# Rework of the prologue of the QKV projection: instruction pinning, per-tile interleaving of weights and norms, and extra TensorE work while inputs arrive

A Trainium2 kernel in Tile, reviewed for correctness before it was run.

## The reference

~~~python
import jax, jax.numpy as jnp
from jax import lax
import numpy as np
D_MODEL = 1024
BATCH = 1
SEQ = 1024
DEPTH = 2
N_MIXERS = 2
N_ATTN_LAYERS = (DEPTH + N_MIXERS - 1) // N_MIXERS
N_GMLP_LAYERS = DEPTH // N_MIXERS
HEAD_DIM = 64
N_HEADS = D_MODEL // HEAD_DIM
N_KV_HEADS = N_HEADS // 4
KV_GROUP = N_HEADS // N_KV_HEADS
Q_WIDTH = N_HEADS * HEAD_DIM
KV_WIDTH = N_KV_HEADS * HEAD_DIM
QKV_WIDTH = Q_WIDTH + 2 * KV_WIDTH
Q_BLOCK = 128
ROPE_THETA = 10000.0
ROPE_PAIRS_AXIS = HEAD_DIM // 4
GRID_W = 64
GMLP_FFN = 6 * D_MODEL
GMLP_HALF = GMLP_FFN // 2
GMLP_CHUNK = 128
GMLP_GROUPS = 16
GMLP_GROUP_WIDTH = GMLP_HALF // GMLP_GROUPS
MLP_HIDDEN = 4 * D_MODEL
N_MOD = 6
EPS = 1e-6
kernel_name = "hybrid_gqa_gmlp_adaln_encoder"
def rmsnorm(x, g):
    xf = x.astype(jnp.float32)
    y = xf * lax.rsqrt(jnp.mean(xf * xf, axis=-1, keepdims=True) + EPS)
    return (y * g).astype(x.dtype)
def layernorm(x, g, b):
    xf = x.astype(jnp.float32)
    mu = jnp.mean(xf, axis=-1, keepdims=True)
    xc = xf - mu
    y = xc * lax.rsqrt(jnp.mean(xc * xc, axis=-1, keepdims=True) + EPS)
    return (y * g + b).astype(x.dtype)
def modulate(h, shift, scale):
    return h * (1.0 + scale[:, None, :]) + shift[:, None, :]
def axial_rope_tables(seq_len):
    t = jnp.arange(seq_len, dtype=jnp.int32)
    rows = seq_len // GRID_W
    row = (t // GRID_W - rows // 2).astype(jnp.float32)
    col = (t % GRID_W - GRID_W // 2).astype(jnp.float32)
    inv_freq = ROPE_THETA ** (-jnp.arange(ROPE_PAIRS_AXIS, dtype=jnp.float32) / ROPE_PAIRS_AXIS)
    ang = jnp.concatenate([row[:, None] * inv_freq, col[:, None] * inv_freq], axis=-1)
    return jnp.cos(ang), jnp.sin(ang)
def apply_rope(x, cos, sin):
    xp = x.astype(jnp.float32).reshape(*x.shape[:-1], HEAD_DIM // 2, 2)
    x1, x2 = xp[..., 0], xp[..., 1]
    c, s = cos[:, None, :], sin[:, None, :]
    out = jnp.stack([x1 * c - x2 * s, x1 * s + x2 * c], axis=-1)
    return out.reshape(x.shape).astype(x.dtype)
def gqa_attention(h, w_qkv, q_g, k_g, w_o, cos, sin):
    B, T, _ = h.shape
    qkv = h @ w_qkv
    q, k, v = jnp.split(qkv, [Q_WIDTH, Q_WIDTH + KV_WIDTH], axis=-1)
    q = apply_rope(rmsnorm(q.reshape(B, T, N_HEADS, HEAD_DIM), q_g), cos, sin)
    k = apply_rope(rmsnorm(k.reshape(B, T, N_KV_HEADS, HEAD_DIM), k_g), cos, sin)
    v = v.reshape(B, T, N_KV_HEADS, HEAD_DIM)
    n_blocks = T // Q_BLOCK
    qb = q.reshape(B, n_blocks, Q_BLOCK, N_KV_HEADS, KV_GROUP, HEAD_DIM).transpose(1, 0, 2, 3, 4, 5)
    scale = HEAD_DIM ** -0.5
    def one_block(q_blk):
        s = jnp.einsum('bqkgd,bskd->bkgqs', q_blk, k).astype(jnp.float32) * scale
        p = jax.nn.softmax(s, axis=-1).astype(v.dtype)
        return jnp.einsum('bkgqs,bskd->bqkgd', p, v)
    o = lax.map(one_block, qb)
    o = o.transpose(1, 0, 2, 3, 4, 5).reshape(B, T, Q_WIDTH)
    return o @ w_o
def chunked_gmlp(h, w_in, b_in, ln_g, ln_b, w_s, b_s, w_out):
    B, T, _ = h.shape
    z = jax.nn.gelu(h @ w_in + b_in, approximate=False)
    u, v = jnp.split(z, 2, axis=-1)
    v = layernorm(v, ln_g, ln_b)
    v = v.reshape(B, T // GMLP_CHUNK, GMLP_CHUNK, GMLP_GROUPS, GMLP_GROUP_WIDTH)
    v = jnp.einsum('gpq,bnqgc->bnpgc', w_s, v) + b_s.T[None, None, :, :, None]
    v = v.reshape(B, T, GMLP_HALF)
    return (u * v) @ w_out
def sq_relu_mlp(h, w_in, w_out):
    return jnp.square(jax.nn.relu(h @ w_in)) @ w_out
def setup_inputs(seed: int = 0) -> dict:
    key = jax.random.key(seed)
    ks = jax.random.split(key, 20)
    def nrm(k, shape, scale):
        return jax.random.normal(k, shape, jnp.float32) * scale
    return {
        "x": nrm(ks[0], (BATCH, SEQ, D_MODEL), 1.0),
        "c": nrm(ks[1], (BATCH, D_MODEL), 1.0),
        "ada_w": nrm(ks[2], (DEPTH, D_MODEL, N_MOD * D_MODEL), 0.5 * D_MODEL ** -0.5),
        "ada_b": nrm(ks[3], (DEPTH, N_MOD * D_MODEL), 0.01),
        "norm1_g": 1.0 + nrm(ks[4], (DEPTH, D_MODEL), 0.05),
        "norm2_g": 1.0 + nrm(ks[5], (DEPTH, D_MODEL), 0.05),
        "attn_w_qkv": nrm(ks[6], (N_ATTN_LAYERS, D_MODEL, QKV_WIDTH), D_MODEL ** -0.5),
        "attn_q_norm_g": 1.0 + nrm(ks[7], (N_ATTN_LAYERS, HEAD_DIM), 0.05),
        "attn_k_norm_g": 1.0 + nrm(ks[8], (N_ATTN_LAYERS, HEAD_DIM), 0.05),
        "attn_w_o": nrm(ks[9], (N_ATTN_LAYERS, Q_WIDTH, D_MODEL), Q_WIDTH ** -0.5),
        "gmlp_w_in": nrm(ks[10], (N_GMLP_LAYERS, D_MODEL, GMLP_FFN), D_MODEL ** -0.5),
        "gmlp_b_in": nrm(ks[11], (N_GMLP_LAYERS, GMLP_FFN), 0.01),
        "gmlp_ln_g": 1.0 + nrm(ks[12], (N_GMLP_LAYERS, GMLP_HALF), 0.05),
        "gmlp_ln_b": nrm(ks[13], (N_GMLP_LAYERS, GMLP_HALF), 0.01),
        "gmlp_w_s": nrm(ks[14], (N_GMLP_LAYERS, GMLP_GROUPS, GMLP_CHUNK, GMLP_CHUNK), GMLP_CHUNK ** -0.5),
        "gmlp_b_s": 1.0 + nrm(ks[15], (N_GMLP_LAYERS, GMLP_GROUPS, GMLP_CHUNK), 0.05),
        "gmlp_w_out": nrm(ks[16], (N_GMLP_LAYERS, GMLP_HALF, D_MODEL), GMLP_HALF ** -0.5),
        "mlp_w_in": nrm(ks[17], (DEPTH, D_MODEL, MLP_HIDDEN), D_MODEL ** -0.5),
        "mlp_w_out": nrm(ks[18], (DEPTH, MLP_HIDDEN, D_MODEL), MLP_HIDDEN ** -0.5),
    }
def reference(x, c, ada_w, ada_b, norm1_g, norm2_g, attn_w_qkv, attn_q_norm_g,
              attn_k_norm_g, attn_w_o, gmlp_w_in, gmlp_b_in, gmlp_ln_g, gmlp_ln_b,
              gmlp_w_s, gmlp_b_s, gmlp_w_out, mlp_w_in, mlp_w_out):
    cond = jax.nn.silu(c)
    cos, sin = axial_rope_tables(x.shape[1])
    for i in range(DEPTH):
        mod = cond @ ada_w[i] + ada_b[i]
        sh1, sc1, g1, sh2, sc2, g2 = jnp.split(mod, N_MOD, axis=-1)
        h = modulate(rmsnorm(x, norm1_g[i]), sh1, sc1)
        j = i // N_MIXERS
        if i % N_MIXERS == 0:
            y = gqa_attention(h, attn_w_qkv[j], attn_q_norm_g[j], attn_k_norm_g[j],
                              attn_w_o[j], cos, sin)
        else:
            y = chunked_gmlp(h, gmlp_w_in[j], gmlp_b_in[j], gmlp_ln_g[j], gmlp_ln_b[j],
                             gmlp_w_s[j], gmlp_b_s[j], gmlp_w_out[j])
        x = x + g1[:, None, :] * y
        h = modulate(rmsnorm(x, norm2_g[i]), sh2, sc2)
        x = x + g2[:, None, :] * sq_relu_mlp(h, mlp_w_in[i], mlp_w_out[i])
    return x
_drawn_inputs = setup_inputs
def setup_inputs(seed=0):
    import zlib
    import numpy as np
    out = dict(_drawn_inputs(seed))
    spreads = {}
    factors = {'norm1_g': 3.169,
     'attn_q_norm_g': 8.0,
     'attn_k_norm_g': 8.0,
     'gmlp_b_in': 8.0,
     'gmlp_ln_g': 5.684,
     'gmlp_ln_b': 48.039,
     'gmlp_b_s': 5.513}
    for name, (base, spread) in spreads.items():
        noise = np.random.default_rng([zlib.crc32(name.encode()), seed]).standard_normal(out[name].shape)
        drawn = base * np.exp(spread * noise) if base else spread * noise
        out[name] = __import__('jax').numpy.asarray(drawn.astype(out[name].dtype))
    for name, factor in factors.items():
        out[name] = (out[name] * factor).astype(out[name].dtype)
    return out
~~~

## The kernel before

This version passed the check below.

Parts that the change does not touch are left out, as marked.

~~~python
import math
from contextlib import ExitStack
import numpy as np
import concourse.bass as bass
import concourse.tile as tile
from concourse import mybir
from concourse._compat import with_exitstack
from concourse.masks import make_identity
F32 = mybir.dt.float32
F32R = mybir.dt.float32r
AF = mybir.ActivationFunctionType
ALU = mybir.AluOpType
AX = mybir.AxisListType
PSUM = bass.MemoryType.PSUM
P = 128
D = 1024
KT = 8
SEQ = 1024
HALF = 512
NH = 16
NKV = 4
HD = 64
EPS = 1e-6
CB = 512
INS = (
# ... lines 26 to 29 left out
def encoder_kernel(ctx: ExitStack, tc: tile.TileContext, t: dict, out: bass.AP):
    nc = tc.nc
    V, S, G, T = nc.vector, nc.scalar, nc.gpsimd, nc.tensor
    const = ctx.enter_context(tc.tile_pool(name="const", bufs=1))
    small = ctx.enter_context(tc.tile_pool(name="small", bufs=3))
    mem = ctx.enter_context(tc.tile_pool(name="mem", bufs=1))
# ... lines 36 to 41 left out
    pinned = [False]
    def hold(ins):
        if pinned[0]:
            pin(ins)
    def slot(dt=F32, shape=(P, 512)):
        return mem.tile(list(shape), dt, tag="t", name=nm("t"), bufs=SLOTS["t"])
    def xslot(dt=F32):
        return mem.tile([P, 512], dt, tag="x", name=nm("x"), bufs=SLOTS["x"])
    part = {}
    def cut(n):
# ... lines 52 to 54 left out
        part.update(es=es, n=n, pool=es.enter_context(tc.tile_pool(name=nm("part"), bufs=1)))
    def cwide(dt=F32, shape=(1024,)):
        return part["pool"].tile([P] + list(shape), dt, tag="c", name=nm("c"), bufs=4)
    def cslot(dt=F32):
        return part["pool"].tile([P, 512], dt, tag="c", name=nm("c"), bufs=8)
    def wide(tag, dt=F32, shape=(1024,)):
        if tag == "c":
            return cwide(dt, shape)
        return mem.tile([P] + list(shape), dt, tag=tag, name=nm(tag), bufs=SLOTS[tag])
    def f32(ap):
        return ap.bitcast(F32)
    ident = const.tile([P, P], F32, name="ident")
    make_identity(nc, ident)
    identr = const.tile([P, P], F32R, name="identr")
    V.tensor_copy(identr, ident)
    ones = const.tile([P, P], F32, name="ones")
    V.memset(ones, 1.0)
    epst = const.tile([P, 1], F32, name="epst")
    V.memset(epst, EPS)
    mhalf = const.tile([P, 1], F32, name="mhalf")
# ... lines 75 to 100 left out
    mod = const.tile([P, 2, 6, KT], F32, name="mod")
    cols = const.tile([P, 208], F32, name="cols")
# ... lines 103 to 106 left out
    amod = const.tile([P, 2, 2, KT], F32, name="amod")
    ngb = const.tile([P, KT], F32, name="ngb")
    cond = []
    def mod_load(layer, j, k, tag="w", late=True):
        raw = wide(tag)
        ld = nc.sync.dma_start(raw, t["ada"][layer, j * KT + k])
        if tag == "w" and late:
            pin(ld)
        acc = mod[:, layer, j, k : k + 1]
        ins = V.scalar_tensor_tensor(raw, raw, 1.0, cond[0], ALU.mult, ALU.mult, accum_out=acc)
        b = adab[:, layer, j, k : k + 1]
        hold(ins)
        if late:
            pin(ins)
            V.tensor_tensor(acc, acc, b, ALU.add)
        elif j == 0:
            hold(S.activation(acc, acc, AF.Identity, bias=b))
        else:
            hold(V.scalar_tensor_tensor(amod[:, layer, 0, k : k + 1], acc, ng[:, layer, 0, k : k + 1],
                                        ngb[:, k : k + 1], ALU.mult, ALU.add))
    def mod_scale(layer, which, k):
        V.scalar_tensor_tensor(amod[:, layer, which, k : k + 1], mod[:, layer, 3 * which + 1, k : k + 1],
                               1.0, ng[:, layer, which, k : k + 1], ALU.add, ALU.mult)
    pending = [(0, j, k) for j in (2, 4, 3) for k in range(KT)]
    late = [(0, 5, k) for k in range(KT)] + [(1, j, k) for j in (2, 3, 5) for k in range(KT)]
    class Slabs:
        def __init__(self, groups):
            self.load = [(g, dt) for g in groups for dt in range(KT)]
            self.work = list(self.load)
            self.raw, self.acc, self.ends, self.n = {}, {}, [], 0
        def ahead(self, n):
            while self.load and len(self.raw) < n:
# ... lines 139 to 141 left out
        def step(self, bank, go):
# ... lines 143 to 150 left out
            if dt == 0:
                self.acc[g] = wide("s")
                pin(G.tensor_scalar(self.acc[g], raw, condc[:, 0:1], None, ALU.mult))
            else:
                pin(G.tensor_scalar(raw, raw, condc[:, dt : dt + 1], None, ALU.mult))
                pin(G.tensor_tensor(self.acc[g], self.acc[g], raw, ALU.add))
            if dt == KT - 1:
                self.ends.append((self.n + 3, g))
        def end(self, g, bank):
            layer, j = g
            acc = self.acc.pop(g)
            ps = bank("am")[:, :KT]
            for k in range(KT):
                pin(T.matmul(ps[:, k : k + 1], acc[:, k * P : (k + 1) * P], ones[:, 0:1], start=True, stop=True))
            V.tensor_tensor(mod[:, layer, j], ps, adab[:, layer, j], ALU.add)
            if j in (1, 4):
                which = j // 3
                V.scalar_tensor_tensor(amod[:, layer, which], mod[:, layer, j], 1.0, ng[:, layer, which],
                                       ALU.add, ALU.mult)
    slabs = Slabs([(1, 1), (1, 0), (1, 4)])
    def mod_ahead():
# ... lines 172 to 174 left out
        def rest():
            acc = mod[:, layer, j, k : k + 1]
            pin(V.scalar_tensor_tensor(raw, raw, 1.0, cond[0], ALU.mult, ALU.mult, accum_out=acc))
            V.tensor_tensor(acc, acc, adab[:, layer, j, k : k + 1], ALU.add)
            if j in (1, 4):
                mod_scale(layer, j // 3, k)
        return rest
    def mods(n, tag="w"):
        for _ in range(min(n, len(pending))):
            layer, j, k = pending.pop(0)
            mod_load(layer, j, k, tag)
            if j in (1, 4):
                mod_scale(layer, j // 3, k)
    def rsqrt_small(ms, n):
        r = small.tile([P, n], F32, tag="r", name=nm("r"))
        if n <= 8:
            G.tensor_tensor(r, ms, mhalf.broadcast_to([P, n]), ALU.pow)
            return r
        y = small.tile([P, n], F32, tag="y", name=nm("y"), bufs=2)
        S.activation(y, ms, AF.Sqrt)
        V.reciprocal(y, y)
        e = small.tile([P, n], F32, tag="e", name=nm("e"), bufs=2)
        V.scalar_tensor_tensor(e, y, -0.5, y, ALU.mult, ALU.mult)
        V.tensor_tensor(e, e, ms, ALU.mult)
        V.scalar_tensor_tensor(r, e, 1.5, y, ALU.add, ALU.mult)
        return r
    class SquareSum:
        def __init__(self):
            self.acc = None
        def add(self, xk, eng=V):
            sq = slot()
            hold(S.activation(sq, xk, AF.Square))
            if self.acc is None:
                self.acc = sq
            else:
                hold(eng.tensor_tensor(self.acc, self.acc, sq, ALU.add))
    def norm_rstd(sqs, bank):
        return norm_rb(norm_ss(sqs, bank), bank)
    def norm_ss(sqs, bank, wide_dg=False):
        acc = sqs.acc
        ps = bank("ss")[:, :4]
        for j in range(4):
            T.matmul(ps[:, j : j + 1], acc[:, j * P : (j + 1) * P], ones[:, 0:1], start=True, stop=True)
        ms = small.tile([P, 4], F32, tag="ms", name=nm("ms"))
        hold(V.tensor_scalar(ms, ps, 1.0 / D, EPS, ALU.mult, ALU.add))
        r = rsqrt_small(ms, 4)
        dg = slot()
        if wide_dg:
            hold(V.tensor_tensor(dg.rearrange("p (j q) -> p j q", j=4), ident.unsqueeze(1).broadcast_to([P, 4, P]),
                                 r.unsqueeze(2).broadcast_to([P, 4, P]), ALU.mult))
            return dg
        for j in range(4):
            S.activation(dg[:, j * P : (j + 1) * P], ident, AF.Copy, scale=r[:, j : j + 1])
        return dg
    def norm_rb(dg, bank, keep=False):
        ps = bank("rb")
        T.matmul(ps, ones, dg, start=True, stop=True)
        if keep:
            return ps
        rb = slot()
        S.copy(rb, ps)
        return rb
    def norm_u(xk, layer, which, k, rb):
        u = slot()
        hold(V.scalar_tensor_tensor(u, xk, amod[:, layer, which, k : k + 1], rb, ALU.mult, ALU.mult))
        return u
    def norm_hl(u, layer, which, k):
        sh = mod[:, layer, 3 * which, k : k + 1]
        hi = slot(F32R)
        hold(S.activation(hi, u, AF.Identity, bias=sh))
        lo = slot(F32R)
        hold(V.scalar_tensor_tensor(lo, u, sh, f32(hi), ALU.add, ALU.subtract))
        return hi, lo
    def norm_apply(xt, layer, which, rb):
        us, hs = [], []
        for k in range(KT + 1):
            if k < KT:
                us.append(norm_u(xt[k], layer, which, k, rb))
            if k:
                hs.append(norm_hl(us[k - 1], layer, which, k - 1))
        return hs
    def split(src, eng=None):
        hi, lo = slot(F32R), slot(F32R)
        S.copy(hi, src)
        (eng or V).tensor_tensor(lo, src, f32(hi), ALU.subtract)
        return hi, lo
    def norm_h(xk, layer, which, k, rb, eng):
        u = slot()
        eng.tensor_tensor(u, xk, rb, ALU.mult)
        S.activation(u, u, AF.Identity, scale=amod[:, layer, which, k : k + 1],
                     bias=mod[:, layer, 3 * which, k : k + 1])
        return u
    def forms_a(xt, layer, which, rb):
        f = {"raw": {}}
        def step(k):
            if k < KT:
                f["raw"][k] = norm_h(xt[k], layer, which, k, rb, G if k in NA else V)
            if k:
                f[("1" if k < 5 else "2", (k - 1) % 4)] = split(f["raw"][k - 1])
        f["todo"] = [lambda k=k: step(k) for k in range(KT + 1)]
        return f
    def more(f, n=1, left=0):
        while f["todo"] and (n > 0 or (left is not None and len(f["todo"]) > left)):
            f["todo"].pop(0)()
            n -= 1
    def forms_b(f, xt, layer, which, rb, order):
        raw = f.pop("raw")
        src = {q: [None] * 4 for q in "345678"}
        src["4"] = [raw[kt + 4] for kt in range(4)]
        b12, b22, t3 = src["5"], src["3"], src["7"]
        def h(kt):
            b12[kt] = norm_h(xt[kt], layer, which, kt, rb, V)
            b22[kt] = norm_h(xt[kt + 4], layer, which, kt + 4, rb, V)
        def forms(kt):
            if kt == 0:
# ... lines 290 to 293 left out
            t3[kt], t2 = slot(), slot()
            V.tensor_tensor(t3[kt], b22[kt], b12[kt], ALU.subtract)
            V.tensor_tensor(t2, b11, t3[kt], ALU.add)
            f[("6", kt)] = split(t2)
            V.tensor_tensor(b12[kt], b12[kt], b11, ALU.subtract)
            V.tensor_tensor(b21, b21, t2, ALU.subtract)
        def later(q):
            for kt in range(4):
# ... lines 302 to 304 left out
    def winograd(wsrc, npair, f, sink, first=0, hook=None, begin=None):
# ... lines 306 to 328 left out
        def prep(i):
# ... lines 330 to 339 left out
            if q == "6":
                a11, a21, a22 = (half(p, c) for c in ("11", "21", "22"))
                V.tensor_tensor(a21, a21, a22, ALU.add)
                V.tensor_tensor(a11, a21, a11, ALU.subtract)
            elif q == "4":
                a12 = half(p, "12")
                V.tensor_tensor(a12, a12, half(p, "11"), ALU.subtract)
            elif q == "7":
                V.tensor_tensor(src, src, half(p, "11"), ALU.subtract)
            S.copy(hi, src)
            V.tensor_tensor(lo, src, f32(hi), ALU.subtract)
            if q == "3":
                for m in (2 * p, 2 * p + 1):
# ... lines 353 to 355 left out
        def run(q, p):
            hi, lo = sf.pop((q, p))
            ps = (bank_y if q in "257" else bank_x)("w" + q)
            for kt in range(4):
                th, tl = f[(q, kt)]
                a = slice(kt * P, (kt + 1) * P)
                T.matmul(ps, hi[:, a], th, start=kt == 0, stop=False)
                T.matmul(ps, hi[:, a], tl, start=False, stop=False)
                T.matmul(ps, lo[:, a], th, start=False, stop=kt == 3)
            if q == "1":
                c1[p] = cslot()
                S.copy(c1[p], ps)
            elif q == "2":
                c = cslot()
# ... lines 370 to 393 left out
        for i in range(LA):
            prep(i)
        yield
        if begin:
            begin()
# ... lines 399 to 407 left out
    def load_x(hf, k):
        x_ = xslot()
        nc.sync.dma_start(x_, t["xT"][k * P : (k + 1) * P, hf * HALF : (hf + 1) * HALF])
        return x_
    p_x = ctx.enter_context(tc.tile_pool(name="p_x", bufs=4, space=PSUM))
    def bank_x(s, shape=(P, 512), dt=F32):
        return p_x.tile(list(shape), dt, tag="mm", name=nm(s))
    def bank_y(s, shape=(P, 512), dt=F32):
        return p_y.tile(list(shape), dt, tag="mm", name=nm(s))
    rowsum = const.tile([P, 8, NH], F32, name="rowsum")
    es_a = ctx.enter_context(ExitStack())
    ps_s = es_a.enter_context(tc.tile_pool(name="ps_s", bufs=2, space=PSUM))
    def bank_s(s, shape=(P, 512), dt=F32):
        return ps_s.tile([P, SEQ], dt, tag="s", name=nm(s))[: shape[0], : shape[1]]
    qn = {}
    kst = {}
    vt = {}
    deferred = {}
    if True:
        wq = {}
        def qkv_w(cb, kp, eng, keep=False):
            for f in qkv_w_steps(cb, kp, eng, keep):
                pass
        def qkv_w_steps(cb, kp, eng, keep):
            raw = wide("c", F32, (2, CB))
            nc.sync.dma_start(raw, t["wqkv"][cb, kp])
            for i in range(2):
                if not keep:
                    hi, lo = slot(F32R), slot(F32R)
                else:
                    hl = wide("s" if kp < 2 else "w", F32R)
                    hi, lo = hl[:, :CB], hl[:, CB:]
                hold(S.copy(hi, raw[:, i]))
                wq[(cb, 2 * kp + i)] = (hi, lo)
            yield
            for i in range(2):
                hi, lo = wq[(cb, 2 * kp + i)]
                hold(eng.tensor_tensor(lo, raw[:, i], f32(hi), ALU.subtract))
        def qkv_mm(cb, kp, ps, hp, part=(0, 1)):
            for i in part:
                k = 2 * kp + i
                wh, wl = wq[(cb, k)]
                for j in range(4):
                    hh = hp[k][0][:, j * P : (j + 1) * P]
                    hl = hp[k][1][:, j * P : (j + 1) * P]
                    T.matmul(ps[j], hh, wh, start=k == 0, stop=False)
                    T.matmul(ps[j], hh, wl, start=False, stop=False)
                    T.matmul(ps[j], hl, wh, start=False, stop=k == KT - 1)
        def banks(y):
            if not y:
                return [bank_x("qkv") for _ in range(4)]
            r = []
            for _ in range(2):
                b = ps_s.tile([P, SEQ], F32, tag="s", name=nm("qkv"))
                r += [b[:, :512], b[:, 512:]]
            return r
        def k_copies(ps):
            raws = []
            for jj in range(2):
                raw = slot()
                for i in range(2):
                    S.copy(raw[:, i * 256 : (i + 1) * 256], ps[2 * jj + i][:, :256])
                raws.append(raw)
            return raws
        def q_copies(ps):
            raws = []
            for j in range(4):
                raw = slot()
                S.copy(raw, ps[j])
                raws.append(raw)
            return raws
        def values(hf, ps):
            for j in range(4):
                v_ = slot(F32R)
                vv = v_.rearrange("p (g s d) -> p g s d", g=NKV, s=2)
                pv = ps[j][:, 256:].rearrange("p (g d) -> p g d", g=NKV)
                S.copy(vv[:, :, 0], pv)
                pin(V.tensor_tensor(vv[:, :, 1], pv, f32(vv[:, :, 0]), ALU.subtract))
                vt[hf * 4 + j] = v_
        def heads(ap, nt=1):
            return ap.rearrange("p (t h d) -> p t h d", t=nt, d=HD)
        def qk_sums(src):
            ss = small.tile([P, len(src), 8], F32, tag="qss", name=nm("qss"))
            for j in range(len(src)):
                sq = slot()
                S.activation(sq, src[j], AF.Square)
                V.tensor_reduce(ss[:, j], sq.rearrange("p (h d) -> p h d", d=HD), AX.X, ALU.add)
            return ss
        def qk_rope(src, i, tt, nt=1, eng=V, add=None):
            def tab(s, a, n):
                c = rt[i][s][:, tt * HD : (tt + nt) * HD].rearrange("p (t d) -> p t d", t=nt)[:, :, a : a + n]
                return c.unsqueeze(2).broadcast_to([P, nt, 8 // nt, n])
            dst, t2 = slot(), slot()
            xv, tv = heads(src, nt), heads(t2, nt)
            eng.tensor_tensor(heads(dst, nt), xv, tab(0, 0, HD), ALU.mult)
            for a, b in ((0, 32), (32, 0)):
                eng.tensor_tensor(tv[:, :, :, a : a + 32], xv[:, :, :, b : b + 32], tab(1, a, 32), ALU.mult)
            (add or eng).tensor_tensor(dst, dst, t2, ALU.add)
            return dst
        def qk_rstd(ss):
# ... lines 508 to 512 left out
        def qk_scale(dst, r, j):
            h8 = dst.rearrange("p (h d) -> p h d", d=HD)
            G.tensor_tensor(h8, h8, r[:, j * 8 : (j + 1) * 8].unsqueeze(2).broadcast_to([P, 8, HD]), ALU.mult)
        def q_rope(hf, cb, src, r, js, add=None):
            for j in js:
                d = qk_rope(src[j], 0, hf * 4 + j, 1, V, add)
                qk_scale(d, r, j)
                qn[(hf * 4 + j, cb - 1)] = d
        def k_rows(hf, src):
            kd = [qk_rope(src[j], 1, hf * 4 + 2 * j, 2) for j in range(2)]
            r = qk_rstd(qk_sums(src))
            for j in range(2):
                qk_scale(kd[j], r, j)
            return kd
        def k_split(kd):
            kk = []
            for j in range(4):
                kh, kl = slot(F32R), slot(F32R)
                src = heads(kd[j // 2], 2)[:, j % 2].unsqueeze(2).broadcast_to([P, NKV, 2, HD])
                hv = kh.rearrange("p (g s d) -> p g s d", g=NKV, s=2)
                S.copy(hv, src)
                V.tensor_tensor(kl.rearrange("p (g s d) -> p g s d", g=NKV, s=2), src, f32(hv), ALU.subtract)
                kk.append((kh, kl))
            return kk
        def kstacks(hf, kk, bank):
            for g in range(NKV):
                for s in range(2):
                    pt = bank("kt", dt=F32R)
                    for j in range(4):
                        T.transpose(pt[:, j * P : (j + 1) * P], kk[j][s][:, g * P : (g + 1) * P], identr)
                    d_ = xslot(F32R)
                    S.copy(d_, f32(pt))
                    kst[(g, hf, s)] = d_
        row = wide("c")
        nc.sync.dma_start(row[0:1, :], t["cond"])
        S.activation(row[0:1, :], row[0:1, :], AF.Silu)
        xs = [load_x(0, k) for k in range(KT)]
        cond[:] = [wide("s")]
        cps = []
        for i in range(2):
            cps.append(bank_x("cb"))
            T.matmul(cps[i], ones[0:1, :], row[0:1, i * 512 : (i + 1) * 512], start=True, stop=True)
        nc.sync.dma_start(cols, t["cols"])
        sq0, sq1 = SquareSum(), SquareSum()
        pinned[0] = True
        for k in range(KT):
            sq0.add(xs[k])
        for i in range(2):
            hold(S.copy(cond[0][:, i * 512 : (i + 1) * 512], cps[i]))
        hold(S.activation(condc, condc, AF.Silu))
        hold(V.scalar_tensor_tensor(ngb, adab[:, 0, 1], 1.0, ng[:, 0, 0], ALU.add, ALU.mult))
        mod_load(0, 1, 0, "w", False)
        rbp = norm_ss(sq0, bank_x, True)
        w00 = qkv_w_steps(0, 0, V, True)
        next(w00)
        mod_load(0, 0, 0, "w", False)
        rbp = norm_rb(rbp, bank_x, True)
        u0 = norm_u(xs[0], 0, 0, 0, rbp)
        for _ in w00:
            pass
        hs = [norm_hl(u0, 0, 0, 0)]
        rb = slot()
        hold(S.copy(rb, rbp))
        for j in (1, 0):
            mod_load(0, j, 1, "w", False)
        hs.append(norm_hl(norm_u(xs[1], 0, 0, 1, rb), 0, 0, 1))
        def first_h(kp):
            pinned[0] = kp == 1
            if kp == 0:
                return
            us = []
            tag = "w" if kp < SW else "c"
            for i in range(2):
                mod_load(0, 1, 2 * kp + i, tag, False)
                mod_load(0, 0, 2 * kp + i, tag, False)
                if i == 0:
                    qkv_w(0, kp, V, True)
            for k in (2 * kp, 2 * kp + 1):
                us.append(norm_u(xs[k], 0, 0, k, rb))
            for i in range(2):
                hs.append(norm_hl(us[i], 0, 0, 2 * kp + i))
            pinned[0] = False
        rt = []
        def tables_load():
            cs = [slot(), slot()]
            nc.sync.dma_start(cs[0], t["rope"][0])
            nc.sync.dma_start(cs[1], t["rope"][1])
            gb = xslot()
            for i in range(2):
                for s in range(2):
                    nc.sync.dma_start(gb[:, (2 * i + s) * HD : (2 * i + s + 1) * HD],
                                      t["qkg"][i, s : s + 1].broadcast_to([P, HD]))
            return cs, gb
        def tables(cs, gb):
            for i in range(2):
                row = []
                for s in range(2):
                    r_ = slot()
                    g_ = gb[:, (2 * i + s) * HD : (2 * i + s + 1) * HD]
                    V.scalar_tensor_tensor(
                        r_.rearrange("p (a d) -> p a d", d=HD),
                        cs[s].rearrange("p (a d) -> p a d", d=HD),
                        0.125 if i == 0 else 1.0,
                        g_.unsqueeze(1).broadcast_to([P, 8, HD]), ALU.mult, ALU.mult)
                    row.append(r_)
                rt.append(row)
        pk, pq = banks(True), banks(False)
        for cb, kp in ((0, 0), (1, 0), (0, 1), (1, 1), (0, 2), (0, 3), (1, 2), (1, 3)):
            if cb == 0:
                first_h(kp)
            else:
                qkv_w(1, kp, V if kp else G)
            if (cb, kp) == TL:
                raw_tables = tables_load()
            if (cb, kp) == (1, 2):
                rk = k_copies(pk)
                values(0, pk)
                qkv_w(2, 0, G)
            if (cb, kp) == (1, 3):
                tables(*raw_tables)
                kd = k_rows(0, rk)
            qkv_mm(cb, kp, pq if cb else pk, hs)
        xs1 = [load_x(1, k) for k in range(KT)]
        ps = banks(True)
        qkv_w(2, 1, V)
        qkv_mm(2, 0, ps, hs)
        r1 = q_copies(pq)
        for k in range(3):
            sq1.add(xs1[k])
        rr = q_sums(r1)
        qkv_w(2, 2, V)
        qkv_mm(2, 1, ps, hs)
        for k in range(3, 6):
            sq1.add(xs1[k])
        qkv_w(2, 3, V)
        for k in range(6, KT):
            sq1.add(xs1[k])
        qkv_mm(2, 2, ps, hs)
        rb1 = norm_rstd(sq1, bank_x)
        hs1 = norm_apply(xs1, 0, 0, rb1)
        qkv_mm(2, 3, ps, hs)
        pk = banks(False)
        qkv_mm(0, 0, pk, hs1)
        rr2 = q_sums(ps)
        q_rope(0, 2, ps, rr2, (0, 1), G)
        qkv_mm(0, 1, pk, hs1)
        q_rope(0, 2, ps, rr2, (2, 3), G)
        qkv_mm(0, 2, pk, hs1)
        qkv_w(2, 0, V, True)
        kk = k_split(kd)
        qkv_mm(0, 3, pk, hs1)
        rk = k_copies(pk)
        values(1, pk)
        pq = banks(True)
        qkv_mm(1, 0, pq, hs1)
        kd = k_rows(1, rk)
        qkv_w(2, 1, V, True)
        qkv_mm(1, 1, pq, hs1)
        kstacks(0, kk, bank_x)
        kk = k_split(kd)
        qkv_mm(1, 2, pq, hs1)
        qkv_w(2, 2, V, True)
        q_rope(0, 1, r1, rr, (0, 1))
        qkv_mm(1, 3, pq, hs1)
        qkv_w(2, 3, V, True)
        r3 = q_copies(pq)
        kstacks(1, kk, bank_x)
        ps = banks(False)
        qkv_mm(2, 0, ps, hs1)
        q_rope(0, 1, r1, rr, (2, 3))
        rr = q_sums(r3)
        r1 = r3
        qkv_mm(2, 1, ps, hs1)
    x = [[None] * KT, [None] * KT]
    on = {}
# ... lines 688 to 695 left out
    def copy_sel():
        for i in range(2):
            s_ = slot(F32R, (32, 512))
            pin(S.copy(s_, sel[i]))
            sel[i] = s_
    def wo_sums(hf):
        ri = small.tile([P, 4, NH], F32, tag="ri", name=nm("ri"), bufs=1)
        V.reciprocal(ri, rowsum[:, 4 * hf : 4 * hf + 4])
        rs = small.tile([P, 4, 2, NH], F32R, tag="rs", name=nm("rs"), bufs=1)
        V.tensor_copy(rs[:, :, 0], ri)
        V.tensor_tensor(rs[:, :, 1], ri, f32(rs[:, :, 0]), ALU.subtract)
        pt = bank_x("rt", (32, 512), F32R)
        for j in range(4):
            T.transpose(pt[:, j * P : (j + 1) * P], rs[:, j].rearrange("p s h -> p (s h)"), identr)
        rT[hf] = slot(F32R, (32, 512))
        S.copy(rT[hf], f32(pt))
    def wo_prep(hf, dt):
        pb = bank_x("bc")
        T.matmul(pb, sel[dt // 4][:, (dt % 4) * P : (dt % 4 + 1) * P], rT[hf], start=True, stop=True)
        o_ = ot.pop((dt, hf))
        V.tensor_tensor(o_, o_, pb, ALU.mult)
        hi, lo = slot(F32R), slot(F32R)
        S.copy(hi, o_)
        (G, V)[hf].tensor_tensor(lo, o_, f32(hi), ALU.subtract)
        on[(dt, hf)] = (hi, lo)
    def wo_mm(m, halves, bank):
        wh, wl = load_w("wo", m)
        ps = {hf: bank("wo") for hf in halves}
        for hf in halves:
            for k in range(KT):
                hi, lo = on[(k, hf)]
                T.matmul(ps[hf], wh[:, k], hi, start=k == 0, stop=False)
                T.matmul(ps[hf], wh[:, k], lo, start=False, stop=False)
                T.matmul(ps[hf], wl[:, k], hi, start=False, stop=k == KT - 1)
        for hf in halves:
            V.scalar_tensor_tensor(x[hf][m], ps[hf], mod[:, 0, 2, m : m + 1], x[hf][m], ALU.mult, ALU.add)
            (sqA, sqB)[hf].add(x[hf][m])
    sqA, sqB = SquareSum(), SquareSum()
    with ExitStack() as es:
        def q_stage(qq, g):
            qh = []
            for j in range(2):
# ... lines 738 to 741 left out
                G.tensor_copy(dv[:, :, 0], src)
                G.tensor_tensor(dv[:, :, 1], src, f32(dv[:, :, 0]), ALU.subtract)
                qh.append(d_)
            return qh
        def q_trans(qh, hp, qst, bank=bank_x):
# ... lines 747 to 751 left out
            d_ = slot(F32R)
            pin(S.copy(d_, f32(pt)))
            qst.append(d_)
        class Unit:
            pass
        def s_stage(u, j):
            ps = ps_s.tile([P, SEQ], F32, tag="s", name=nm("s"))
# ... lines 759 to 763 left out
            mx = small.tile([P, 1], F32, tag="mx", name=nm("mx"))
# ... lines 765 to 895 left out
    p_y = ctx.enter_context(tc.tile_pool(name="p_y", bufs=4, space=PSUM))
    dram = ctx.enter_context(tc.tile_pool(name="dram", bufs=1, space=bass.MemoryType.DRAM))
    class Out:
        def __init__(self, wsrc, forms, nblk, gate):
# ... lines 900 to 906 left out
            self.kept = {(b, q, p): dram.tile([P, 512], F32, name=nm("wf"))
# ... lines 908 to 943 left out
        def load_kept(self, *k):
            self.w[k] = slot()
            nc.sync.dma_start(self.w[k], self.kept[k])
        def keep(self, b, q, p, a):
            if b < self.nblk - 1:
                nc.sync.dma_start(self.kept[(b, q, p)], a)
# ... lines 950 to 1043 left out
    OUT_FORMS = "1234567"
    def spread(tiles, dst, spare, eng):
        b11, b12, b21, b22 = (tiles[a] for a in ((0, 0), (0, 1), (1, 0), (1, 1)))
        t3 = spare()
# ... lines 1048 to 1055 left out
    def forms_dram(n):
        return [{q: dram.tile([P, 512], F32, name=nm("hf")) for q in OUT_FORMS} for _ in range(n)]
    xd = [[dram.tile([P, 512], F32, name=nm("xd")) for _ in range(KT)] for _ in range(2)]
# ... lines 1059 to 1065 left out
    XL = {-1: (0, 0), 2: (0, 1), 6: (1, 0), 10: (1, 1)}
    class Halves:
# ... lines 1068 to 1083 left out
        def step(self):
# ... lines 1085 to 1088 left out
            if k == 0:
                self.part[j] = small.tile([P, 2, KT], F32, tag="half", name=nm("half"), bufs=2)
# ... lines 1091 to 1185 left out
    def add_sq(hf, m):
        sq[hf].add(x[hf][m], V if hf else G)
    def norm_hook(layer, which, bank):
        dg = []
        def hook(m):
# ... lines 1191 to 1212 left out
    vd = [[dram.tile([2, P, 2, 256], F32, name=nm("vd")) for _ in range(4)] for _ in range(6)]
    st = small.tile([P, 8, 6, 6], F32, tag="st", name="st", bufs=1)
    def wino_v(f, hook):
# ... lines 1216 to 1226 left out
        def prep(p, q, kt):
# ... lines 1228 to 1242 left out
            if kt == 3 and p < 2 and q in "7543":
                load(p + 1, *{"7": (0, 0), "5": (0, 1), "4": (1, 1), "3": (1, 0)}[q])
        def sink(c, cb, tt):
            S.activation(c, c, AF.Gelu)
            nc.scalar.dma_start(vd[cb][tt // 2][:, :, tt % 2].rearrange("e p c -> p e c"),
# ... lines 1248 to 1331 left out
    def gmlp(f, sqB, done, hook):
# ... lines 1333 to 1347 left out
        mv = small.tile([P, 8, 2], F32, tag="mv", name=nm("mv"), bufs=1)
        for j in range(8):
            V.bn_aggr(mv[:, j], st[:, j].rearrange("p a b -> p (a b)"))
        ms = small.tile([P, 8], F32, tag="ms", name=nm("ms"))
        V.tensor_scalar(ms, mv[:, :, 1], EPS, None, ALU.add)
        r = rsqrt_small(ms, 8)
        nmr = small.tile([P, 8], F32, tag="nmr", name=nm("nmr"))
        V.scalar_tensor_tensor(nmr, mv[:, :, 0], -1.0, r, ALU.mult, ALU.mult)
        uv = forms_dram(12)
        out_ = Out(t["wgo"], uv, 3, mod[:, 1, 2])
        us, vs, mixed, stores = {}, {}, {}, []
        def sink(c, m, hf):
            S.activation(c, c, AF.Gelu, bias=bu[:, m : m + 1])
            us[(m, hf)] = c
        def load_v(p):
            vs[p] = []
# ... lines 1364 to 1367 left out
        def norm_v(p, j):
            v_ = vs[p][j // 2][:, j % 2]
            S.activation(v_, v_, AF.Identity, scale=r[:, j : j + 1], bias=nmr[:, j : j + 1])
        def mix(ct, hf):
            ps = bank_x("mix")
            c0 = (ct % 2) * P
            for j in range(4):
                for g, a, n in pieces[ct]:
                    T.matmul(ps[a : a + n, j * P : (j + 1) * P],
                             vs[ct // 2][2 * hf + j // 2][:, j % 2, c0 + a : c0 + a + n],
                             ws[g // 4][:, (g % 4) * P : (g % 4 + 1) * P], start=True, stop=True)
            w_ = cslot()
            V.scalar_tensor_tensor(
# ... lines 1381 to 1383 left out
        def times(p, j, hf):
            w_ = mixed[(2 * p + j, hf)]
            (G if (j, hf) in TG else V).tensor_tensor(w_, w_, us.pop((2 * p + j, hf)), ALU.mult)
            q = early((j, hf))
            if q:
# ... lines 1389 to 1422 left out
        for _ in winograd(lambda m: t["wu"][m], 12, f, sink, 0, at_u):
            pass
        upto(n + 9)
        while stores:
            stores.pop(0)()
        load_xs(*XL[-1])
        def at_out(i):
            if i == CUT:
                cut(4)
            if i in XL:
                load_xs(*XL[i])
            if i >= out_.n - out_.tail:
                hook(i - out_.n + out_.tail)
            if i == out_.n - PRE:
                next(mlp1)
        out_.run(at_out, done)
    sqB = sq[1]
    sq[1] = SquareSum()
    mlp1_fs, mlp1_sqs = [None], [sq[1]]
    mlp1 = mlp(1, mlp1_fs, mlp1_sqs, lambda *a: store(*a), None)
    gmlp(fg[0], sqB, add_sq, norm_hook(1, 1, bank_y))
    def store(hf, m):
        nc.sync.dma_start(out[m * P : (m + 1) * P, hf * HALF : (hf + 1) * HALF], x[hf][m])
    mlp1_fs[0] = fg[1]
    for _ in mlp1:
        pass
    part["es"].close()
SLOTS = {"t": 58, "x": 16, "w": 4, "s": 5}
AHEAD = 1
TL = (0, 3)
LA = 3
LAV = 3
SD = 9
TA = 3
FIRST = 6
OUT_PRE = 6
FS = 5
FA = 3
LO = 3
TG = ((0, 0), (1, 0), (1, 1), (0, 1))
CUT = 8
MX = 2
LW = 5
SW = 3
WA = 6
LW2 = 2
HK = 3
LK = 4
HB = (2, 1)
HBV = 1
PRE = 2
WO_AT = 53
MODS = 32
RQ = 3
RW = 2
NA = (7,)
WOM = (0, 2, 1, 1, 2, 3, 4, 1)
PREP = ((0, 1, 2), (3, 4, 5), (6, 7))
ORDER = "s00 v20 t10 q10 h10 t11 e00 s01 h11 t12 h12 v21 t13 e01 h13 v22 v23 q00 f20 m00"
def _pack(inp):
# ... lines 1483 to 1493 left out
    w = a["attn_w_qkv"][0]
    wq, wk, wv = w[:, hp[:1024]], w[:, hp[1024:1280]], w[:, 1280:]
    w = np.concatenate([wk, wv, wq], 1)
    t["wqkv"] = w.reshape(4, 2, P, 3, CB).transpose(3, 0, 2, 1, 4)
    sw = np.concatenate([perm[32:], perm[:32]])
# ... lines 1499 to 1512 left out
    pos = np.arange(SEQ)
    row = (pos // 64 - 8).astype(np.float32)
    col = (pos % 64 - 32).astype(np.float32)
    inv = (10000.0 ** (-np.arange(16, dtype=np.float32) / np.float32(16))).astype(np.float32)
    ang = np.concatenate([row[:, None] * inv, col[:, None] * inv], -1).astype(np.float64)
    cos, sin = np.cos(ang), np.sin(ang)
    rope = np.stack([np.concatenate([cos, cos], -1), np.concatenate([-sin, sin], -1)]).astype(np.float32)
# ... lines 1520 to 1527 left out
def kernel(**inputs):
    import concourse.bacc as _bacc
    from concourse.bass_utils import run_bass_kernel_spmd as _run
    t = _pack({k: np.asarray(v) for k, v in inputs.items()})
    nc = _bacc.Bacc("TRN2", target_bir_lowering=False, num_devices=1)
    arrays, aps = {}, {}
    for k, v in t.items():
        arrays[f"in_{k}_dram"] = v
        aps[k] = nc.dram_tensor(f"in_{k}_dram", v.shape, mybir.dt.from_np(v.dtype), kind="ExternalInput").ap()
    out = nc.dram_tensor("out_0_dram", (D, SEQ), F32, kind="ExternalOutput").ap()
# ... lines 1538 to 1543 left out
~~~

## The change

The start of the kernel is dominated by waiting for inputs, so the first half of the QKV projection is rescheduled one 128-row k-tile at a time. Each `first_h(k)` now produces one normalised tile, with the high and low parts of the weights for column blocks 0 and 1 interleaved between its steps, and for k=0 to 5 the matmuls for both blocks follow at once. Matmuls in this stretch join the pinned order that ScalarE and VectorE already had. Small matmuls on `ones` or on a squared input (`stay`, counts in `STAY`) write a scratch PSUM tile to keep TensorE busy, so its clock does not drop before the real work begins.

~~~diff
--- before.py
+++ after.py
@@ -207,15 +207,16 @@
             if self.acc is None:
                 self.acc = sq
             else:
                 hold(eng.tensor_tensor(self.acc, self.acc, sq, ALU.add))
+            return sq
     def norm_rstd(sqs, bank):
         return norm_rb(norm_ss(sqs, bank), bank)
     def norm_ss(sqs, bank, wide_dg=False):
         acc = sqs.acc
         ps = bank("ss")[:, :4]
         for j in range(4):
-            T.matmul(ps[:, j : j + 1], acc[:, j * P : (j + 1) * P], ones[:, 0:1], start=True, stop=True)
+            hold(T.matmul(ps[:, j : j + 1], acc[:, j * P : (j + 1) * P], ones[:, 0:1], start=True, stop=True))
         ms = small.tile([P, 4], F32, tag="ms", name=nm("ms"))
         hold(V.tensor_scalar(ms, ps, 1.0 / D, EPS, ALU.mult, ALU.add))
         r = rsqrt_small(ms, 4)
         dg = slot()
@@ -227,9 +228,9 @@
             S.activation(dg[:, j * P : (j + 1) * P], ident, AF.Copy, scale=r[:, j : j + 1])
         return dg
     def norm_rb(dg, bank, keep=False):
         ps = bank("rb")
-        T.matmul(ps, ones, dg, start=True, stop=True)
+        hold(T.matmul(ps, ones, dg, start=True, stop=True))
         if keep:
             return ps
         rb = slot()
         S.copy(rb, ps)
@@ -237,15 +238,18 @@
     def norm_u(xk, layer, which, k, rb):
         u = slot()
         hold(V.scalar_tensor_tensor(u, xk, amod[:, layer, which, k : k + 1], rb, ALU.mult, ALU.mult))
         return u
+    def norm_hi(u, layer, which, k):
+        hi = slot(F32R)
+        hold(S.activation(hi, u, AF.Identity, bias=mod[:, layer, 3 * which, k : k + 1]))
+        return hi
+    def norm_lo(u, hi, layer, which, k):
+        lo = slot(F32R)
+        hold(V.scalar_tensor_tensor(lo, u, mod[:, layer, 3 * which, k : k + 1], f32(hi), ALU.add, ALU.subtract))
+        return hi, lo
     def norm_hl(u, layer, which, k):
-        sh = mod[:, layer, 3 * which, k : k + 1]
-        hi = slot(F32R)
-        hold(S.activation(hi, u, AF.Identity, bias=sh))
-        lo = slot(F32R)
-        hold(V.scalar_tensor_tensor(lo, u, sh, f32(hi), ALU.add, ALU.subtract))
-        return hi, lo
+        return norm_lo(u, norm_hi(u, layer, which, k), layer, which, k)
     def norm_apply(xt, layer, which, rb):
         us, hs = [], []
         for k in range(KT + 1):
             if k < KT:
@@ -425,11 +429,12 @@
     deferred = {}
     if True:
         wq = {}
         def qkv_w(cb, kp, eng, keep=False):
-            for f in qkv_w_steps(cb, kp, eng, keep):
-                pass
-        def qkv_w_steps(cb, kp, eng, keep):
+            raw = qkv_hi(cb, kp, keep)
+            for i in range(2):
+                qkv_lo(cb, kp, raw, i, eng)
+        def qkv_hi(cb, kp, keep):
             raw = wide("c", F32, (2, CB))
             nc.sync.dma_start(raw, t["wqkv"][cb, kp])
             for i in range(2):
                 if not keep:
@@ -438,22 +443,22 @@
                     hl = wide("s" if kp < 2 else "w", F32R)
                     hi, lo = hl[:, :CB], hl[:, CB:]
                 hold(S.copy(hi, raw[:, i]))
                 wq[(cb, 2 * kp + i)] = (hi, lo)
-            yield
-            for i in range(2):
-                hi, lo = wq[(cb, 2 * kp + i)]
-                hold(eng.tensor_tensor(lo, raw[:, i], f32(hi), ALU.subtract))
+            return raw
+        def qkv_lo(cb, kp, raw, i, eng):
+            hi, lo = wq[(cb, 2 * kp + i)]
+            hold(eng.tensor_tensor(lo, raw[:, i], f32(hi), ALU.subtract))
         def qkv_mm(cb, kp, ps, hp, part=(0, 1)):
             for i in part:
                 k = 2 * kp + i
                 wh, wl = wq[(cb, k)]
                 for j in range(4):
                     hh = hp[k][0][:, j * P : (j + 1) * P]
                     hl = hp[k][1][:, j * P : (j + 1) * P]
-                    T.matmul(ps[j], hh, wh, start=k == 0, stop=False)
-                    T.matmul(ps[j], hh, wl, start=False, stop=False)
-                    T.matmul(ps[j], hl, wh, start=False, stop=k == KT - 1)
+                    hold(T.matmul(ps[j], hh, wh, start=k == 0, stop=False))
+                    hold(T.matmul(ps[j], hh, wl, start=False, stop=False))
+                    hold(T.matmul(ps[j], hl, wh, start=False, stop=k == KT - 1))
         def banks(y):
             if not y:
                 return [bank_x("qkv") for _ in range(4)]
             r = []
@@ -547,52 +552,62 @@
         nc.sync.dma_start(row[0:1, :], t["cond"])
         S.activation(row[0:1, :], row[0:1, :], AF.Silu)
         xs = [load_x(0, k) for k in range(KT)]
         cond[:] = [wide("s")]
+        def stay(n, src):
+            dm = bank_s("dm")
+            for _ in range(n):
+                hold(T.matmul(dm[:, :P], ones, src[:, :P], start=True, stop=True))
+        pinned[0] = True
         cps = []
         for i in range(2):
             cps.append(bank_x("cb"))
-            T.matmul(cps[i], ones[0:1, :], row[0:1, i * 512 : (i + 1) * 512], start=True, stop=True)
+            hold(T.matmul(cps[i], ones[0:1, :], row[0:1, i * 512 : (i + 1) * 512], start=True, stop=True))
+        stay(STAY[0], ones)
         nc.sync.dma_start(cols, t["cols"])
         sq0, sq1 = SquareSum(), SquareSum()
-        pinned[0] = True
         for k in range(KT):
-            sq0.add(xs[k])
+            sq = sq0.add(xs[k])
+            if k in (4, 6):
+                stay(STAY[k // 2 - 1], sq)
         for i in range(2):
             hold(S.copy(cond[0][:, i * 512 : (i + 1) * 512], cps[i]))
         hold(S.activation(condc, condc, AF.Silu))
         hold(V.scalar_tensor_tensor(ngb, adab[:, 0, 1], 1.0, ng[:, 0, 0], ALU.add, ALU.mult))
         mod_load(0, 1, 0, "w", False)
         rbp = norm_ss(sq0, bank_x, True)
-        w00 = qkv_w_steps(0, 0, V, True)
-        next(w00)
+        raw0 = qkv_hi(0, 0, True)
         mod_load(0, 0, 0, "w", False)
+        raw1 = qkv_hi(1, 0, False)
+        stay(STAY[3], ones)
         rbp = norm_rb(rbp, bank_x, True)
-        u0 = norm_u(xs[0], 0, 0, 0, rbp)
-        for _ in w00:
-            pass
-        hs = [norm_hl(u0, 0, 0, 0)]
+        stay(STAY[4], ones)
         rb = slot()
-        hold(S.copy(rb, rbp))
-        for j in (1, 0):
-            mod_load(0, j, 1, "w", False)
-        hs.append(norm_hl(norm_u(xs[1], 0, 0, 1, rb), 0, 0, 1))
-        def first_h(kp):
-            pinned[0] = kp == 1
-            if kp == 0:
-                return
-            us = []
-            tag = "w" if kp < SW else "c"
-            for i in range(2):
-                mod_load(0, 1, 2 * kp + i, tag, False)
-                mod_load(0, 0, 2 * kp + i, tag, False)
+        hs = []
+        def first_h(k):
+            nonlocal raw0, raw1
+            kp, i = divmod(k, 2)
+            if k:
+                tag = "w" if kp < SW else "c"
+                mod_load(0, 1, k, tag, False)
+                mod_load(0, 0, k, tag, False)
                 if i == 0:
-                    qkv_w(0, kp, V, True)
-            for k in (2 * kp, 2 * kp + 1):
-                us.append(norm_u(xs[k], 0, 0, k, rb))
-            for i in range(2):
-                hs.append(norm_hl(us[i], 0, 0, 2 * kp + i))
-            pinned[0] = False
+                    raw0 = qkv_hi(0, kp, True)
+            u = norm_u(xs[k], 0, 0, k, rb if k else rbp)
+            hi = norm_hi(u, 0, 0, k)
+            if k == 0:
+                hold(S.copy(rb, rbp))
+            elif i == 0 and kp < 3:
+                raw1 = qkv_hi(1, kp, False)
+            if k < 7:
+                qkv_lo(0, kp, raw0, i, V)
+            hs.append(norm_lo(u, hi, 0, 0, k))
+            if kp < 3:
+                qkv_lo(1, kp, raw1, i, V)
+            elif i == 0:
+                qkv_lo(0, kp, raw0, 1, V)
+            else:
+                qkv_w(1, kp, V)
         rt = []
         def tables_load():
             cs = [slot(), slot()]
             nc.sync.dma_start(cs[0], t["rope"][0])
@@ -616,23 +631,23 @@
                         g_.unsqueeze(1).broadcast_to([P, 8, HD]), ALU.mult, ALU.mult)
                     row.append(r_)
                 rt.append(row)
         pk, pq = banks(True), banks(False)
-        for cb, kp in ((0, 0), (1, 0), (0, 1), (1, 1), (0, 2), (0, 3), (1, 2), (1, 3)):
-            if cb == 0:
-                first_h(kp)
-            else:
-                qkv_w(1, kp, V if kp else G)
-            if (cb, kp) == TL:
+        for k in range(KT):
+            if k == 6:
                 raw_tables = tables_load()
-            if (cb, kp) == (1, 2):
-                rk = k_copies(pk)
-                values(0, pk)
-                qkv_w(2, 0, G)
-            if (cb, kp) == (1, 3):
-                tables(*raw_tables)
-                kd = k_rows(0, rk)
-            qkv_mm(cb, kp, pq if cb else pk, hs)
+            first_h(k)
+            qkv_mm(0, k // 2, pk, hs, (k % 2,))
+            if k < 6:
+                qkv_mm(1, k // 2, pq, hs, (k % 2,))
+        pinned[0] = False
+        rk = k_copies(pk)
+        values(0, pk)
+        qkv_w(2, 0, G)
+        qkv_mm(1, 3, pq, hs, (0,))
+        tables(*raw_tables)
+        kd = k_rows(0, rk)
+        qkv_mm(1, 3, pq, hs, (1,))
         xs1 = [load_x(1, k) for k in range(KT)]
         ps = banks(True)
         qkv_w(2, 1, V)
         qkv_mm(2, 0, ps, hs)
@@ -1448,9 +1463,9 @@
         pass
     part["es"].close()
 SLOTS = {"t": 58, "x": 16, "w": 4, "s": 5}
 AHEAD = 1
-TL = (0, 3)
+STAY = (8, 6, 4, 6, 4)
 LA = 3
 LAV = 3
 SD = 9
 TA = 3
~~~

## The check

The check is the build for the chip, then a run in the instruction-level simulator with its race detector on. The run must end, and the outputs must be finite and agree with the reference within bounds. The ways it can end:

A. it passes
B. a data race: two accesses to the same memory (SBUF, PSUM or DRAM) that nothing orders, a PSUM bank conflict among them
C. a semaphore race: a wait that different increments can meet, or an increment or clear that is not ordered with a wait and can change what the wait sees
D. deadlock or hang: instructions wait on each other for ever, whether the build finds the cycle, the simulator stops, or the run times out
E. NaN or inf turns up in an output or on the way
F. wrong values: finite, but they differ from the reference by more than the check allows
G. a read of memory that was never written or still holds another tile's data, or an access out of bounds
H. the build refuses the kernel: no space, an operand or instruction that the hardware rules do not allow, or a check of the builder such as low-precision accumulation
I. the chip stops the program with an error

## The review, before the run

**Pinned order against slots (deadlock).** This is the largest risk, because `pinned[0]` now stays true from the `cps` matmuls through `first_h(7)`, and TensorE is pinned too. Pins follow program order, and so do first writes within a tag. A cycle therefore needs some tag whose live tiles exceed its slots when the code is read straight down.

- `c`, 4 wide slots: `row` dies after the `cps` matmuls. `raw0` and `raw1` of one `kp` are last read at the odd `k`, by `qkv_lo(0, kp, raw0, i, V)` and `qkv_lo(1, kp, raw1, i, V)`, before the next pair is written. At k=6 two `mod_load` tiles and `raw0` are used, with both low halves taken there. k=7 adds two `mod_load` tiles and `qkv_w(1, 3, V)`. At most three are live.
- `s`, 5 slots: `cond` takes one and kp 0 and 1 of block 0 take two each, which is exactly five.
- `w`, 4 slots: kp 2 keeps two from k=4. The two loads of k=5 use the other two and die in VectorE before kp 3 takes them at k=6.
- `t`, 58 slots: `k_rows` has 16 for `wq[(1, *)]`, 16 for `hs`, 4 for `vt`, 4 for block 2, up to 6 for tables, 2 for `rk` and a few temporaries. That is about 52, and it is the same set as before.
- `x`, 16 slots: eight `xs` and `gb`, then `xs1`, in the old order.

**PSUM.** `p_x` has four banks. `cps` takes two, `ss` one and `rb` one, and `pq` then needs all four. All are read before `qkv_mm(1, 0, ...)`: by the `cond` copies, by `ms`, and by `norm_u(0)` and `S.copy(rb, rbp)`. The two reads of `rbp` cannot overlap, since ScalarE runs `norm_hi(0)`, which needs `u`, before the copy.

`ps_s` has two tiles of two banks. Five `dm` tiles rotate through them, and `pk` follows. Nothing reads `dm`, so reuse is TensorE after TensorE. The Trainium skill's PSUM page says matmuls complete in program order. The first `pk` matmul in each bank has `start=k == 0`, so no scratch value or written bit survives.

**TensorE chain.** The order is `cps`, `stay` 0, `stay` on squares 4 and 6, `ss`, `stay` 3, `rb`, `stay` 4, then the projection. Squares do not depend on TensorE. The `cond` copies follow the squares on ScalarE and need only `cps`. There is no cycle. A square read by `stay` keeps its slot until that matmul ends, because Tile tracks the read.

**Coverage of weights and tiles.** Low parts of block 0 come at k=0 to 5 one each, and at k=6 both (`if k < 7` gives i=0, the `elif i == 0` gives i=1). Block 1 has kp 0 to 2 one half per `k`, and kp 3 whole at k=7. `qkv_mm(0, k // 2, pk, hs, (k % 2,))` runs eight times. Block 1 runs for k=0 to 5 in the loop and for k=6 and 7 after it. Each accumulator has one start at k=0 and one stop at k=7, and each sits in its own bank.

**Python scope.** `nonlocal raw0, raw1` finds both names bound in the enclosing function. `sq = sq0.add(xs[k])` reuses a name that later code treats as a dict of `SquareSum`. That dict can only be built later, and the old version already needed it assigned before use. `TL` has no other visible use. `STAY[k // 2 - 1]` gives indices 1 and 2.

**Numerics.** The products and their accumulation order are unchanged. One low part moves from GpSimd to VectorE with the same fp32 subtraction. `dm` feeds nothing.

**Least trusted place.** The never-read `dm` tiles deserve the least trust: they are handed from one tile to the next and then to `pk` with only TensorE writing them.

A 90%, B 3%, C 1%, D 3%, E 0.5%, F 1%, G 0.5%, H 1%, I 0%

Forecast: A.

## The result

The version passed the check. It also gave the right result on a Trainium2 chip.

## Why

The version passed the check and was right on a Trainium2 chip. No run with a part left out is shown, so the reasons below come from the code. The slips named are not run.

**Weight slots under pinning.** Block 0 is kept for the second half, since `qkv_mm(0, 0, pk, hs1)` and its successors read it again without a reload.
- Tag `s` has five slots: `cond` takes one, and kp 0 and 1 take two each.
- Tag `w` has four. In `first_h(4)` the two `mod_load` tiles and kp 2's two kept tiles fill it.
- The loads of k=5 reuse the slots of the loads of k=4, and kp 3's kept tiles at k=6 reuse those of k=5.
- From then on all four `w` slots are kept. The loads of k=7 fit because `tag = "w" if kp < SW else "c"` sends them to `c`.

With `SW` at 4, `mod_load(0, 1, 7, ...)` would need a `w` slot. The four holders, kept block 0 tiles written at k=4 and k=6, stand earlier in the code. Their last readers, the `hs1` matmuls, stand later and follow k=7 in the code. The load would wait for those readers, and they could not be reached: a deadlock.

**Raw weights.** `raw0` and `raw1` are replaced only at even `k`. Their low halves are taken by the preceding odd `k`, or both at k=6 for kp 3. Block 0's index 7 depends on `elif i == 0: qkv_lo(0, kp, raw0, 1, V)`, because `if k < 7` skips it at k=7. Without that branch, the low half of that `hl` tile would never be written, and the matmul with `wl` would read it.

**The broadcast norm.** k=0 reads `rbp` in PSUM, and later trips read `rb`. `hold(S.copy(rb, rbp))` stands after `norm_hi` at k=0. On ScalarE the copy thus follows an instruction that needs `u`, which VectorE makes from `rbp`. The two engines do not read that bank together. If the copy came after trip 1's `norm_u`, that read would find `rb` unwritten.

**PSUM banks.** `p_x` serves two `cps` banks, `ss` and `rb`, then four for `pq`. Every earlier reader comes before `qkv_mm(1, 0, ...)` in code order: the `cond` copies, `ms`, `norm_u` at k=0 and the copy to `rb`.

The five `dm` tiles rotate through the two `ps_s` slots that `pk` then takes. Only TensorE writes `dm`, and nothing reads it. The Trainium skill, page "PSUM — Partial Sum Buffer", says that matmuls finish in program order and that a group's first matmul, when flagged as first, overwrites. `start=k == 0` on each `pk` bank therefore removes the scratch values. Lose that start flag, and on a chip the `ones` products would be summed into the first 128 columns of the banks `dm` used.

**Accumulation.** Each accumulator meets k=0 to 7 once, in order. Block 0 runs wholly in the loop. Block 1 runs for k=0 to 5 there, and for 6 and 7 afterwards through the parts `(0,)` and `(1,)`. `qkv_w(1, kp, V)` at k=7 writes its last weights before either.

**Not settled.** The bodies of `pin` and `nm` are not printed, so the exact edges that pinning adds are inferred from the calls. The evidence says nothing about speed, nor whether the counts in `STAY` help.

## On a chip

A simulator pass leaves open whether the scratch matmuls keep TensorE's clock up on silicon: the Trainium skill, page "TensorE: Matmul & The Clock Gate", describes a free-running activity window whose phase varies from run to run. The chip run shown settles that the result is right and says nothing of time.

## The review in hindsight

The forecast was right. The deciding step was the slot count in program order for `c`, `s` and `w`, joined to the TensorE chain. That closed the main danger of pinning a third engine. The `w` line, with kp 2's kept pair, the dying loads of k=5 and then kp 3, fills its tag, as the `s` line does, and it was counted correctly.

Counting 16 for `wq[(1, *)]` was also right, since block 1 is read again with `hs1`.

There is a small real flaw. "One low part moves from GpSimd to VectorE" undercounts: the old `qkv_w(1, kp, V if kp else G)` made two low parts at kp 0, and both moved. Nothing depends on the number. The review also named `dm` as least trusted, though all its writes and the later `pk` writes sit on one in-order engine. The `w` tag, where all four slots end up kept, had less margin.

## What to carry to other kernels

When a change pins instructions of one more engine to program order, walk the code straight down and count the live tiles of each tag, with tiles kept for a later phase counted as never freed. When a loop is cut into finer steps with special first and last trips, list for each index which trip writes each half and which trip reads it. For scratch matmuls into a bank that real accumulation later uses, check that nothing reads them, that the same engine writes both, that no real group is open in that bank while they run, and that the real group opens with a start flag.
